# A change to a kernel

A Trainium2 kernel in raw Bass. Each change is traced through the code before it is run; then its result is given, and at the end why.

## The inputs

From the reference program:

~~~python
D_MODEL = 1024
BATCH = 1
SEQ = 512
DEPTH = 1
DEC_BATCH = 1
DEC_SEQ = 2048
PAST_LEN = 128
HEAD_DIM = 64
N_HEADS = 8
N_KV_HEADS = 2
ATTN_W = N_HEADS * HEAD_DIM
KV_W = N_KV_HEADS * HEAD_DIM
CONV_W = D_MODEL - ATTN_W
CONV_GROUPS = 8
CONV_K = 31
WINDOW = 128
BLOCK = 128
D_FF = 2816
FFN_CONV_K = 3
IN_W = ATTN_W + 2 * KV_W + 2 * CONV_W
NEG_INF = -1e30
kernel_name = "hymba_swa_conformer_convffn_encoder"
_drawn_inputs = setup_inputs
def setup_inputs(seed: int = 0) -> dict:
    key = jax.random.key(seed)
    ks = jax.random.split(key, 20)
    f32 = jnp.float32
    nrm = lambda k, shape, s: jax.random.normal(k, shape, dtype=f32) * s
    L = DEPTH
    return {
        "x_prompt": nrm(ks[0], (BATCH, SEQ, D_MODEL), 1.0),
        "x_sample": nrm(ks[1], (DEC_BATCH, DEC_SEQ, D_MODEL), 1.0),
        "norm1_g": 1.0 + nrm(ks[2], (L, D_MODEL), 0.02),
        "w_in": nrm(ks[3], (L, D_MODEL, IN_W), D_MODEL ** -0.5),
        "q_norm_g": 1.0 + nrm(ks[4], (L, HEAD_DIM), 0.02),
        "k_norm_g": 1.0 + nrm(ks[5], (L, HEAD_DIM), 0.02),
        "attn_sink": nrm(ks[6], (L, N_HEADS), 0.5),
        "conv_dw_w": nrm(ks[7], (L, CONV_K, CONV_W), CONV_K ** -0.5),
        "conv_dw_b": nrm(ks[8], (L, CONV_W), 0.02),
        "conv_ln_g": 1.0 + nrm(ks[9], (L, CONV_W), 0.02),
        "conv_ln_b": nrm(ks[10], (L, CONV_W), 0.02),
        "w_out": nrm(ks[11], (L, D_MODEL, D_MODEL), D_MODEL ** -0.5),
        "norm2_g": 1.0 + nrm(ks[12], (L, D_MODEL), 0.02),
        "ffn_w_gate": nrm(ks[13], (L, D_MODEL, D_FF), D_MODEL ** -0.5),
        "ffn_w_up": nrm(ks[14], (L, D_MODEL, D_FF), D_MODEL ** -0.5),
        "ffn_dw_w": nrm(ks[15], (L, FFN_CONV_K, D_FF), FFN_CONV_K ** -0.5),
        "ffn_dw_b": nrm(ks[16], (L, D_FF), 0.02),
        "ffn_w_down": nrm(ks[17], (L, D_FF, D_MODEL), D_FF ** -0.5),
    }
def setup_inputs(seed=0):
    import zlib
    import numpy as np
    out = dict(_drawn_inputs(seed))
    spreads = {}
    factors = {'norm1_g': 5.109,
     'q_norm_g': 8.0,
     'k_norm_g': 8.0,
     'attn_sink': 4.739,
     'conv_dw_b': 11.722,
     'conv_ln_g': 19.151,
     'conv_ln_b': 17.843,
     'norm2_g': 4.075,
     'ffn_dw_b': 5.963}
    for name, (base, spread) in spreads.items():
        noise = np.random.default_rng([zlib.crc32(name.encode()), seed]).standard_normal(out[name].shape)
        drawn = base * np.exp(spread * noise) if base else spread * noise
        out[name] = __import__('jax').numpy.asarray(drawn.astype(out[name].dtype))
    for name, factor in factors.items():
        out[name] = (out[name] * factor).astype(out[name].dtype)
    return out
~~~

## The kernel

This version passes the check below. Parts that the changes do not touch are left out, as marked.

~~~python
from contextlib import ExitStack
import numpy as np
import concourse.bass as bass
from concourse import mybir
F32 = mybir.dt.float32
F32R = mybir.dt.float32r
ALU = mybir.AluOpType
ACT = mybir.ActivationFunctionType
P = 128
D_MODEL = 1024
PROMPT, SAMPLE = 512, 2048
TOKENS = PROMPT + SAMPLE
HEADS, KV_HEADS, HEAD_DIM = 8, 2, 64
GROUP = HEADS // KV_HEADS
ATTN_W = HEADS * HEAD_DIM
KV_W = KV_HEADS * HEAD_DIM
CONV_W = D_MODEL - ATTN_W
TAPS = 31
HALO = TAPS // 2
WINDOW = 128
D_FF = 2816
FFN_TAPS = 3
KT = D_MODEL // P
CT = CONV_W // P
FT = D_FF // P
AT = ATTN_W // P
TA = 256
STEPS = TOKENS // TA
PROJ = 2 * CT + 2 + AT
NORMED = 1 + AT
F_V, F_G = NORMED, NORMED + 1
SLOTS = 5
NORM_ROWS = NORMED * KV_HEADS
C_PICK = 2 * P
C_SPREAD = C_PICK + 2 * NORM_ROWS - KV_HEADS
C_BIAS = C_SPREAD + NORMED * P
TB = 512
CHUNKS = TOKENS // TB
BLOCKS = TB // P
UNITS = BLOCKS * KV_HEADS
BAND = 3 * P
CONV_UNITS = CHUNKS * CT
PAIR_OPS = 2 * TAPS
CONV_OPS = CONV_UNITS * TAPS
SQUARE_AFTER = (4, 5, 7, 8, 10)
GLU_AFTER = (0,)
CONV_A = (0, 0, 41, 41, 42, 46, 46, 46, 46, 40)
CONV_B_UNIT = (5, 6, 7, 7, 0)
CONV_B_OUT = (3, 3, 5, 1, 6, 3, 2, 2)
CONV_B_CHUNKS = 3
OUT_BANKS = (4, 5, 7)
PROMPT_U = PROMPT + 2 * HALO
U_COLS = PROMPT_U + SAMPLE + 2 * HALO
TC = 428
WINDOWS = 6
OUT_COLS = TC * WINDOWS
PAD_COLS = OUT_COLS + 2
PAD_SPANS = ((0, 1), (1 + PROMPT, 1), (2 + TOKENS, PAD_COLS - TOKENS - 2))
ZERO_STORES = 4 + 2 * len(PAD_SPANS)
TH = TC + 2
W_PIECE = 8
DOWN_PIECES = -(-FT // W_PIECE)
TILES_F = 2 * FT
TILES_D = KT * DOWN_PIECES
TILES_W = TILES_F + TILES_D
RING = 4
NEG = -1e30
PARAM_SPLIT = [("g1", KT), ("g2", KT), ("conv_w", CT * TAPS), ("conv_b", CT), ("ln_g", CT), ("ln_b", CT),
               ("ffn_w", FT * FFN_TAPS), ("ffn_b", FT), ("q_g", 1), ("k_g", 1), ("sink", HEADS)]
PARAM_AT = {}
PARAM_COLS = 0
# ... lines 72 to 74 left out
def padded(c):
    return 1 + TB * c + (1 if TB * c >= PROMPT else 0)
def u_window(c):
    return 0 if c == 0 else PROMPT_U + TB * (c - 1)
def u_column(t):
    return HALO + TA * t if TA * t < PROMPT else PROMPT_U + HALO + TA * t - PROMPT
def unit_last_op(unit):
    return PAIR_OPS * (unit // 2) + PAIR_OPS - 2 + unit % 2
def encoder_layer(nc, x, x_tok, w_in, w_out, w_ffn, w_down, params, consts, y):
    with ExitStack() as ctx:
        def dram(name, shape):
            return nc.dram_tensor(name, shape, F32, kind="Internal").ap()
# ... lines 87 to 93 left out
        def sb(name, shape, dt=F32):
            return ctx.enter_context(nc.sbuf_tensor(name, shape, dt))
        def pair(name, shape, dt=F32):
            return [sb(f"{name}{i}", shape, dt) for i in range(2)]
        def sem(name):
            return ctx.enter_context(nc.semaphore(name))
        bank = [ctx.enter_context(nc.psum_tensor(f"bank{i}", [P, 512], F32)) for i in range(8)]
# ... lines 101 to 113 left out
        R_QK = KT * tile_b
        R_LO = PROJ * tile_b
        R_LO2 = R_LO + KT * tile_b
        R_H1 = 2 * PROJ * tile_b
        R_SM = R_H1 + 2 * 4 * KT * TA
        R_QN = R_SM + 8 * 4 * TA + 4 * NORMED * P
        R_CV = R_QN + NORMED * 4 * TA
        conv_b = -(-4 * (TB + 2 * HALO) // 32) * 32 + 4 * TB
        R_PR = R_CV + 4 * conv_b
        place_end = R_PR + 43 * 1024
        def at(offset, name, shape, dt=F32):
            size = 4 * int(np.prod(shape[1:]))
            assert offset + size <= place_end, name
            return nc.alloc_sbuf_tensor_at(name, shape, dt, offset=base0 + offset), offset + -(-size // 32) * 32
        def run(offset, *specs):
            got = []
            for name, shape, dt in specs:
                t, offset = at(offset, name, shape, dt)
                got.append(t)
            return got
# ... lines 134 to 153 left out
        S, PT = [s0, s1], [pt0, pt1]
        xb, cat_hi, cat_lo, tmp1 = run(R_LO2, ("xb", [P, KT, TB], F32), ("cat_hi", [P, KT, TB], F32R),
                                       ("cat_lo", [P, KT, TB], F32R), ("tmp1", [P, TB], F32))
        qw, kw, bias, cc, ln_acc, wo_r0, wo_r1, ln_st = run(
            R_PR, ("qw", [P, AT, TB], F32), ("kw", [P, TB + 2 * P], F32), ("bias", [P, HEADS, BAND], F32),
            ("cc", [P, CT, TB], F32), ("ln_acc", [P, TB], F32), ("wo_r0", [P, KT * P], F32), ("wo_r1", [P, KT * P], F32),
            ("ln_st", [P, TB], F32))
# ... lines 161 to 172 left out
        def mid_hi(f):
            return mid[:, bass.ds(f * (2 * TC), TC)]
        def mid_lo(f):
            return mid[:, bass.ds(f * (2 * TC) + TC, TC)]
# ... lines 177 to 182 left out
        def col(name, i=0):
            return par[:, PARAM_AT[name] + i:PARAM_AT[name] + i + 1]
# ... lines 185 to 228 left out
        s_l = {k: sem(f"ln_{k}") for k in ("added", "sum", "mean", "centred", "squared", "sq_added", "var", "log",
                                           "scale", "scaled", "swish", "hi", "lo")}
# ... lines 231 to 240 left out
        s_t = sem("probs_transposed")
        s_pt = sem("probsT_copied")
# ... lines 243 to 273 left out
        def proj_bank(n):
            return bank[n % SLOTS][:, 0:TA]
        spread_bank = [bank[7], bank[5]]
        block = ctx.enter_context(nc.Block())
        def kts(c, n):
            first = n == 0 and c in (0, 1)
            last = n == BLOCKS - 1 and c in (0, CHUNKS - 1)
            return [k for k in range(3) if not (k == 0 and first) and not (k == 2 and last)]
        def band_blocks(c):
            return (1 if c in (0, 1) else 0), BLOCKS + 2 - (1 if c in (0, CHUNKS - 1) else 0)
        def unit_of(U):
            c, u = divmod(U, UNITS)
            n, g = divmod(u, KV_HEADS)
            return c, n, g, kts(c, n)
        t_seq = {}
        for U in range(UNITS * CHUNKS):
            for kt in unit_of(U)[3]:
                t_seq[U, kt] = len(t_seq)
        def t_end(U):
            return t_seq[U, unit_of(U)[3][-1]] + 1
        @block.sync
        def _(sp):
            def load_x(t):
                if t >= 2:
                    sp.wait_ge(s_hf, KT * (t - 1))
                sp.dma_start(xs[t % 2][:], x[:, :, TA * t:TA * (t + 1)]).then_inc(s_x[t % 2], 16)
            def load_xt(t):
                if t >= 1:
                    sp.wait_ge(s_hlo, t)
                sp.dma_start(xt, x_tok[t]).then_inc(s_xt, 16)
            def store_qk(t, m):
                M = NORMED * t + m
                sp.wait_ge(s_qn, M + 1)
                dst = k_d if m == 0 else q_d[m - 1]
                sp.dma_start(dst[:, TA * t:TA * (t + 1)], qk[m][:]).then_inc(s_qst[m], 16)
            def store_u(t, j):
                sp.wait_ge(s_u, CT * t + j + 1)
                sp.dma_start(u_d[j, :, u_column(t):u_column(t) + TA], ub[j % 2][:]).then_inc(s_ust[j % 2], 16)
            def load_qk(c):
                if c > 0:
                    sp.wait_ge(s_qk, GROUP * UNITS * c)
                else:
                    for m in range(NORMED):
                        sp.wait_ge(s_qst[m], 16 * (STEPS - 1))
                sp.dma_start(qw[:], q_d.rearrange("t p n -> p t n")[:, :, TB * c:TB * (c + 1)]).then_inc(s_qkl, 16)
                n0, n1 = band_blocks(c)
                t0 = BLOCKS * c - 1
                sp.dma_start(kw[:, P * n0:P * n1], k_d[:, P * (t0 + n0):P * (t0 + n1)]).then_inc(s_qkl, 16)
            def load_v(c):
                if c > 0:
                    sp.wait_ge(s_pv, UNITS * c)
                n0, n1 = band_blocks(c)
                t0 = BLOCKS * c - 1
                sp.dma_start(vw[:, n0:n1, :], v_d[t0 + n0:t0 + n1].rearrange("n p d -> p n d")).then_inc(s_vl, 16)
            def load_cc(c):
                for j in range(CT):
                    sp.wait_ge(s_cst[j], 16 * (c + 1))
                if c > 0:
                    sp.wait_ge(s_l["lo"], c)
                sp.dma_start(cc[:], c_d.rearrange("j p n -> p j n")[:, :, TB * c:TB * (c + 1)]).then_inc(s_cc, 16)
            def load_wo(o):
                if o >= 2:
                    sp.wait_ge(s_wolo, o - 1)
                sp.dma_start(wo_raw[o % 2][:], w_out[o].rearrange("p k n -> p (k n)")).then_inc(s_wor[o % 2], 16)
            def load_weight(n, slot, src):
                sp.wait_ge(s_flo, n + 1)
                sp.dma_start(wraw[slot][:], src).then_inc(s_rw[slot], 16)
            load_xt(0)
# ... lines 342 to 395 left out
            for o in range(2, KT):
                load_wo(o)
            for c in range(CHUNKS):
                if c + 1 < CHUNKS:
                    load_cc(c + 1)
                    load_qk(c + 1)
                    load_v(c + 1)
                else:
                    sp.wait_ge(s_pv, UNITS * CHUNKS)
                    sp.wait_ge(s_l["lo"], CHUNKS)
                    for i in range(4):
                        sp.wait_ge(s_cst[i], 16 * CHUNKS)
                    sp.wait_ge(s_h2st[0], 16 * KT // 2)
                    sp.wait_ge(s_h2st[1], 16 * KT // 2)
                    sp.wait_ge(s_zst, 16 * ZERO_STORES)
                    sp.dma_start(hw_raw[:], h2_d.rearrange("k p n -> p k n")[:, :, 0:TH]).then_inc(s_hw, 16)
                    for n in range(2):
                        sp.dma_start(wraw[n][:], w_ffn[n]).then_inc(s_rw[n], 16)
                sp.wait_ge(s_x2, KT * (c + 1))
                sp.dma_start(x2_d.rearrange("k p n -> p k n")[:, :, padded(c):padded(c) + TB], xb[:]) \
                  .then_inc(s_x2st, 16)
                if c + 1 == CHUNKS:
                    sp.wait_ge(s_wo, KT * CHUNKS)
                    for n in range(2, 2 * RING):
                        load_weight(n, n % RING, w_ffn[n])
                for k in range(KT):
                    sp.wait_ge(s_h2, KT * c + k + 1)
                    sp.dma_start(h2_d[k, :, padded(c):padded(c) + TB], tmp[k % 2][:]).then_inc(s_h2st[k % 2], 16)
                if c + 1 < CHUNKS:
                    sp.wait_ge(s_x2st, 16 * (c + 1))
                    sp.dma_start(xb[:], x[:, :, TB * (c + 1):TB * (c + 2)]).then_inc(s_xb, 16)
            sp.wait_ge(s_x2st, 16 * CHUNKS)
            for i in range(2):
                sp.wait_ge(s_h2st[i], 16 * KT // 2 * CHUNKS)
            for w in range(WINDOWS):
                base = TILES_W * w
# ... lines 432 to 474 left out
        def _(act):
            def token_squares(t):
                act.wait_ge(s_xt, 16 * (t + 1))
                for b in range(TA // P):
                    nc.scalar.activation(xt[:, b, :], xt[:, b, :], ACT.Square,
                                         accum_out=t_ss[t % 2][:, b:b + 1]).then_inc(s_tsq, 1)
            def token_root(t):
                act.wait_ge(s_tsq, TA // P * (t + 1))
                if t >= 2:
                    act.wait_ge(s_trs, t - 1)
                nc.scalar.activation(t_rt[t % 2][:], t_ss[t % 2][:], ACT.Sqrt, bias=eps[:, 0:1],
                                     scale=1.0 / D_MODEL).then_inc(s_trt, 1)
            def h_high(t):
                act.wait_ge(s_hf, KT * (t + 1))
                if t >= 2:
                    act.wait_ge(s_pj, PROJ * (t - 1))
                if t == 1:
                    act.wait_ge(s_wlo, PROJ)
                nc.scalar.activation(h_hi[t % 2][:], hb[:], ACT.Copy).then_inc(s_hhi, 1)
            def qk_square(t, m):
                M = NORMED * t + m
                act.wait_ge(s_pj, PROJ * t + m + 1)
                if M >= 2:
                    act.wait_ge(s_qss, M - 1)
                if t > 0:
                    act.wait_ge(s_qst[m], 16 * t)
                nc.scalar.activation(qk[m][:], proj_bank(PROJ * t + m), ACT.Copy).then_inc(s_qc, 1)
                nc.scalar.activation(q_sq[M % 2][:], proj_bank(PROJ * t + m), ACT.Square).then_inc(s_qs, 1)
            def qk_root(t):
                act.wait_ge(s_qss, NORMED * (t + 1))
                if t > 0:
                    act.wait_ge(s_qri, t)
                nc.scalar.activation(q_root[0:NORM_ROWS, :], bank[5][0:NORM_ROWS, 0:TA], ACT.Sqrt,
                                     bias=eps[0:NORM_ROWS, 0:1], scale=1.0 / HEAD_DIM).then_inc(s_qrt, 1)
            def ln_mean(c):
                act.wait_ge(s_l["sum"], c + 1)
                if c > 0:
                    act.wait_ge(s_l["scaled"], c)
                nc.scalar.activation(ln_st[:], bank[6][:], ACT.Copy, scale=1.0 / CONV_W).then_inc(s_l["mean"], 1)
            def ln_squares(c, half):
                act.wait_ge(s_l["centred"], c + 1)
                if c == 0 and not half:
                    for m in range(NORMED):
                        act.wait_ge(s_qst[m], 16 * STEPS)
                for j in (2 * half, 2 * half + 1):
                    if half:
                        act.wait_ge(s_l["sq_added"], (CT - 1) * c + 1)
                    elif c > 1:
                        act.wait_ge(s_h2st[j], 16 * KT // 2 * (c - 1))
                    elif c == 0 and j == 1:
                        act.wait_ge(s_qsp, NORMED * STEPS)
                    nc.scalar.activation(tmp[j % 2][:], cc[:, j, :], ACT.Square).then_inc(s_l["squared"], 1)
            def ln_scale(c):
                act.wait_ge(s_l["var"], c + 1)
                nc.scalar.activation(ln_st[:], bank[6][:], ACT.Ln, bias=eps[:, 1:2],
                                     scale=1.0 / CONV_W).then_inc(s_l["log"], 1)
                act.wait_ge(s_l["log"], c + 1)
                nc.scalar.activation(ln_st[:], ln_st[:], ACT.Exp, scale=-0.5).then_inc(s_l["scale"], 1)
            def ln_swish(c):
                act.wait_ge(s_l["scaled"], c + 1)
                for j in range(CT):
                    nc.scalar.activation(cc[:, j, :], cc[:, j, :], ACT.Silu, bias=col("ln_b", j),
                                         scale=col("ln_g", j)).then_inc(s_l["swish"], 1)
            def ln_high(c):
                act.wait_ge(s_l["swish"], CT * (c + 1))
                if c > 0:
                    act.wait_ge(s_wo, KT * c)
                nc.scalar.activation(cat_hi[:, AT:KT, :], cc[:], ACT.Copy).then_inc(s_l["hi"], 1)
            def wo_high(o):
                act.wait_ge(s_wor[o % 2], 16 * (o // 2 + 1))
                nc.scalar.activation(wo_hi[:, o].rearrange("p k n -> p (k n)"), wo_raw[o % 2][:], ACT.Copy) \
                  .then_inc(s_wohi, 1)
            act.wait_ge(s_set, 4)
            token_squares(0)
            act.wait_ge(s_wr[0], 16)
            nc.scalar.activation(win_hi[:, 0].rearrange("p k n -> p (k n)"), w_raw[0], ACT.Copy).then_inc(s_whi, 1)
            token_root(0)
            for f in range(1, PROJ):
                if f == 3:
                    h_high(0)
                act.wait_ge(s_wr[f % 4], 16 * (f // 4 + 1))
                nc.scalar.activation(win_hi[:, f].rearrange("p k n -> p (k n)"), w_raw[f % 4], ACT.Copy) \
                  .then_inc(s_whi, 1)
                if f in SQUARE_AFTER:
                    qk_square(0, SQUARE_AFTER.index(f))
            token_squares(1)
            for t in range(STEPS):
# ... lines 562 to 565 left out
                if t > 0:
                    act.wait_ge(s_u, CT * t)
                nc.scalar.activation(v_raw[:], proj_bank(PROJ * t + F_V), ACT.Copy).then_inc(s_vr, 1)
                qk_root(t)
                if not last:
# ... lines 571 to 573 left out
                if t > 0:
                    act.wait_ge(s_vst, 16 * t)
                nc.scalar.activation(vb[:], bank[6][:, TA:2 * TA], ACT.Copy).then_inc(s_v, 1)
                for j in range(CT):
                    n = PROJ * t + F_G + 2 * j + 1
# ... lines 579 to 594 left out
            def exps(U):
                act.wait_ge(s_nm, U + 1)
                if U >= 2:
                    act.wait_ge(s_dn, U - 1)
                ks = unit_of(U)[3]
                for t in range(GROUP):
                    s_ = S[U % 2][:, t, P * ks[0]:P * (ks[-1] + 1)]
                    nc.scalar.activation(s_, s_, ACT.Exp, bias=nm4[U % 2][:, t:t + 1],
                                         accum_out=rs4[U % 2][:, t:t + 1]).then_inc(s_ex, 1)
                act.wait_ge(s_es, U + 1)
                nc.scalar.activation(ee4[U % 2][:], es4[U % 2][:], ACT.Exp).then_inc(s_ee, 1)
            def normalise(U):
                act.wait_ge(s_ri, U + 1)
                ks = unit_of(U)[3]
                for t in range(GROUP):
                    p_ = S[U % 2][:, t, P * ks[0]:P * (ks[-1] + 1)]
                    nc.scalar.activation(p_, p_, ACT.Copy, scale=ri4[U % 2][:, t:t + 1]).then_inc(s_p, 1)
            def copy_t(U):
                if U >= 2:
                    act.wait_ge(s_pv, U - 1)
                for kt in unit_of(U)[3]:
                    act.wait_ge(s_t, t_seq[U, kt] + 1)
                    nc.scalar.activation(PT[U % 2][:, kt, :], bank[4 + t_seq[U, kt] % 2][:], ACT.Copy) \
                      .then_inc(s_pt, 1)
            def attn_high(U):
                c, n, g, _ = unit_of(U)
                act.wait_ge(s_pv, U + 1)
                if c > 0 and n == 0:
                    act.wait_ge(s_wo, KT * c)
                rows = slice(HEAD_DIM * g, HEAD_DIM * (g + 1))
                nc.scalar.activation(cat_hi[rows, 0:AT, P * n:P * (n + 1)],
                                     bank[7][rows, :].rearrange("p (t q) -> p t q", t=AT), ACT.Copy) \
                  .then_inc(s_ahi, 1)
            def norm2_scale(c):
                act.wait_ge(s_n2m, c + 1)
                nc.scalar.activation(n2_rs[:], bank[6][:], ACT.Ln, bias=eps[:, 0:1],
                                     scale=1.0 / D_MODEL).then_inc(s_n2l, 1)
                act.wait_ge(s_n2l, c + 1)
                nc.scalar.activation(n2_rs[:], n2_rs[:], ACT.Exp, scale=-0.5).then_inc(s_n2s, 1)
            def weight_high(n, slot, turn):
                act.wait_ge(s_rw[slot], 16 * (turn + 1))
                act.wait_ge(s_used, n + 1)
                nc.scalar.activation(whi[slot][:], wraw[slot][:], ACT.Copy).then_inc(s_fhi, 1)
            def window_high(w):
                act.wait_ge(s_hw, 16 * (w + 1))
                if w > 0:
                    act.wait_ge(s_used, RING + TILES_W * (w - 1) + TILES_F)
                nc.scalar.activation(hw_hi[:], hw_raw[:], ACT.Copy).then_inc(s_hwhi, 1)
            exps(0)
            exps(1)
            normalise(0)
            for c in range(CHUNKS):
                for u in range(UNITS):
                    U = UNITS * c + u
                    if u > 0:
                        attn_high(U - 1)
                    copy_t(U)
                    if u + 1 < UNITS:
                        normalise(U + 1)
                    if u + 2 < UNITS:
                        exps(U + 2)
                    if c == 0:
                        wo_high(u)
                    elif u == 1:
                        norm2_scale(c - 1)
                    if c == 0 and u == 2:
                        ln_swish(0)
                    if u == 4:
                        ln_high(c)
                attn_high(UNITS * c + UNITS - 1)
                more = c + 1 < CHUNKS
                for o in range(KT):
                    n = KT * c + o
                    act.wait_ge(s_x2, n + 1)
                    if o >= 2:
                        act.wait_ge(s_n2a, (KT - 1) * c + max(o - 2, 1))
                    elif c == 0:
                        act.wait_ge(s_wolo, KT)
                    else:
# ... lines 674 to 696 left out
            def gate_up(w, i, s):
                base, turns = TILES_W * w, TILES_W // RING * w
                J = FT * w + 2 * i + s
                for r in range(2):
                    tile = 2 * s + 2 + r
                    weight_high(base + 4 * i + tile, tile % RING, turns + i + tile // RING)
                act.wait_ge(s_used, RING + base + 4 * i + 2 * s + 1)
                act.wait_ge(s_c3, J + 1)
                nc.scalar.activation(gb[s][:], bank[s][:, 0:TH], ACT.Copy).then_inc(s_gb, 1)
                act.wait_ge(s_c3, J + 3)
                nc.scalar.activation(cv[s][:], cv[s][:], ACT.Silu).then_inc(s_sl, 1)
                act.wait_ge(s_m, J + 3)
                nc.scalar.activation(mid_hi(2 * i + s), mb[s][:], ACT.Copy).then_inc(s_mhi, 1)
            gate_up(0, 0, 0)
            norm2_scale(CHUNKS - 1)
            gate_up(0, 0, 1)
            for w in range(WINDOWS):
                base = TILES_W * w
                turns = TILES_W // RING * w
                with act.Fori(1 if w == 0 else 0, FT // 2) as i:
                    for s in range(2):
                        gate_up(w, i, s)
                for o in range(KT):
                    for s in range(DOWN_PIECES):
                        n = TILES_F + DOWN_PIECES * o + s + 2
                        if base + n < TILES_W * WINDOWS:
                            weight_high(base + n, n % RING, turns + n // RING)
                    if o == 2 and w + 1 < WINDOWS:
                        window_high(w + 1)
        @block.vector
        def _(dve):
            def conv_ops(first, count):
                for m in range(first, min(first + count, CONV_OPS)):
                    two, r = divmod(m, PAIR_OPS)
                    tap, unit = r // 2, 2 * two + r % 2
                    j = unit % CT
                    win, acc = conv_win[unit % 4], conv_acc[unit % 4]
                    w_tap = par[:, PARAM_AT["conv_w"] + TAPS * j + tap:PARAM_AT["conv_w"] + TAPS * j + tap + 1]
                    if tap == 0:
                        dve.wait_ge(s_win[unit % 4], 16 * (unit // 4 + 1))
                        if unit >= 4:
                            dve.wait_ge(s_cst[unit % 4], 16 * (unit // 4))
                        nc.vector.tensor_scalar(acc[:], win[:, 0:TB], w_tap, col("conv_b", j), ALU.mult, ALU.add) \
                          .then_inc(s_cv, 1)
                    else:
                        dve.wait_ge(s_cv, m - 1)
                        nc.vector.scalar_tensor_tensor(acc[:], win[:, tap:tap + TB], w_tap, acc[:],
                                                       ALU.mult, ALU.add).then_inc(s_cv, 1)
            def conv_slot(t, i, slots):
                lo, hi = CONV_A[t] * i // slots, CONV_A[t] * (i + 1) // slots
                conv_ops(sum(CONV_A[:t]) + lo, hi - lo)
# ... lines 748 to 752 left out
            def w_low(f):
                dve.wait_ge(s_whi, f + 1)
                nc.vector.tensor_tensor(win_lo[:, f].rearrange("p k n -> p (k n)"), w_raw[f % 4],
                                        win_hi[:, f].rearrange("p k n -> p (k n)").bitcast(F32), ALU.subtract) \
                  .then_inc(s_wlo, 1)
            def norm_h(t):
                dve.wait_ge(s_nst, t + 1)
                dve.wait_ge(s_x[t % 2], 16 * (t // 2 + 1))
                if t > 0:
                    dve.wait_ge(s_hlo, t)
                for k in range(KT):
                    nc.vector.scalar_tensor_tensor(hb[:, k, :], xs[t % 2][:, k, :], col("g1", k), bank[6][:, 0:TA],
                                                   ALU.mult, ALU.mult).then_inc(s_hf, 1)
            def h_low(t):
                dve.wait_ge(s_hhi, t + 1)
                nc.vector.tensor_tensor(h_lo[t % 2][:], hb[:], h_hi[t % 2][:].bitcast(F32), ALU.subtract) \
                  .then_inc(s_hlo, 1)
            def token_inverse(t):
                dve.wait_ge(s_trt, t + 1)
                if t >= 2:
                    dve.wait_ge(s_nst, t - 1)
                nc.vector.reciprocal(t_rs[t % 2][:], t_rt[t % 2][:]).then_inc(s_trs, 1)
            def qk_inverse(t):
                dve.wait_ge(s_qrt, t + 1)
                if t > 0:
                    dve.wait_ge(s_qsp, NORMED * t)
                nc.vector.reciprocal(q_inv[0:NORM_ROWS, :], q_root[0:NORM_ROWS, :]).then_inc(s_qri, 1)
            def qk_norm(t, m):
                M = NORMED * t + m
                dve.wait_ge(s_qc, M + 1)
                dve.wait_ge(s_qsp, M + 1)
                nc.vector.scalar_tensor_tensor(qk[m][:], qk[m][:], col("k_g") if m == 0 else qg[:, 0:1],
                                               spread_bank[m % 2][:, 0:TA], ALU.mult, ALU.mult).then_inc(s_qn, 1)
            def glu(t, j):
                g = CT * t + j
                dve.wait_ge(s_sig, g + 1)
                if g >= 2:
                    dve.wait_ge(s_ust[j % 2], 16 * (g // 2))
                nc.vector.tensor_tensor(ub[j % 2][:], proj_bank(PROJ * t + F_G + 2 * j), sig[j % 2][:], ALU.mult) \
                  .then_inc(s_u, 1)
            def ln_add(c):
                dve.wait_ge(s_cc, 16 * (c + 1))
                if c > 0:
                    dve.wait_ge(s_l["var"], c)
                nc.vector.tensor_tensor(ln_acc[:], cc[:, 0, :], cc[:, 1, :], ALU.add).then_inc(s_l["added"], 1)
                for j in range(2, CT):
                    dve.wait_ge(s_l["added"], (CT - 1) * c + j - 1)
                    nc.vector.tensor_tensor(ln_acc[:], ln_acc[:], cc[:, j, :], ALU.add).then_inc(s_l["added"], 1)
            def ln_centre(c):
                dve.wait_ge(s_l["mean"], c + 1)
                nc.vector.tensor_tensor(cc[:], cc[:], ln_st[:].rearrange("p (o n) -> p o n", o=1)
                                        .to_broadcast([P, CT, TB]), ALU.subtract).then_inc(s_l["centred"], 1)
            def ln_add_squares(c, half):
                n = (CT - 1) * c
                if not half:
                    dve.wait_ge(s_l["squared"], CT * c + 2)
                    nc.vector.tensor_tensor(ln_acc[:], tmp[0][:], tmp[1][:], ALU.add).then_inc(s_l["sq_added"], 1)
                else:
                    for j in (2, 3):
                        dve.wait_ge(s_l["squared"], CT * c + j + 1)
                        dve.wait_ge(s_l["sq_added"], n + j - 1)
                        nc.vector.tensor_tensor(ln_acc[:], ln_acc[:], tmp[j % 2][:], ALU.add) \
                          .then_inc(s_l["sq_added"], 1)
            def ln_apply(c):
                dve.wait_ge(s_l["scale"], c + 1)
                nc.vector.tensor_tensor(cc[:], cc[:], ln_st[:].rearrange("p (o n) -> p o n", o=1)
                                        .to_broadcast([P, CT, TB]), ALU.mult).then_inc(s_l["scaled"], 1)
            def ln_low(c):
                dve.wait_ge(s_l["hi"], c + 1)
                nc.vector.tensor_tensor(cat_lo[:, AT:KT, :], cc[:], cat_hi[:, AT:KT, :].bitcast(F32), ALU.subtract) \
                  .then_inc(s_l["lo"], 1)
            w_low(0)
            token_inverse(0)
            w_low(1)
            norm_h(0)
            w_low(2)
            h_low(0)
            for f in range(3, PROJ):
                w_low(f)
            slots = 14
# ... lines 833 to 867 left out
            def add_bias(U):
                c, n, g, ks = unit_of(U)
                cols = slice(P * ks[0], P * (ks[-1] + 1))
                if U >= 2:
                    dve.wait_ge(s_t, t_end(U - 2))
                if U == 0:
                    dve.wait_ge(s_bias, 16)
                    dve.wait_ge(s_pj, PROJ * STEPS)
                for t in range(GROUP):
                    dve.wait_ge(s_qk, GROUP * U + t + 1)
                    nc.vector.tensor_tensor_reduce(out=S[U % 2][:, t, cols], in0=bank[t][:, cols],
                                                   in1=bias[:, GROUP * g + t, cols], scale=1.0, scalar=NEG,
                                                   op0=ALU.add, op1=ALU.max, accum_out=mx[U % 2][:, t:t + 1]) \
                      .then_inc(s_sb, 1)
                sink = par[:, PARAM_AT["sink"] + GROUP * g:PARAM_AT["sink"] + GROUP * (g + 1)]
                dve.wait_ge(s_sb, GROUP * (U + 1))
                nc.vector.tensor_tensor(m4[U % 2][:], mx[U % 2][:], sink, ALU.max).then_inc(s_m4, 1)
                dve.wait_ge(s_m4, U + 1)
                nc.vector.tensor_scalar(nm4[U % 2][:], m4[U % 2][:], -1.0, None, ALU.mult).then_inc(s_nm, 1)
                nc.vector.tensor_tensor(es4[U % 2][:], sink, m4[U % 2][:], ALU.subtract).then_inc(s_es, 1)
            def invert_sums(U):
                dve.wait_ge(s_ex, GROUP * (U + 1))
                dve.wait_ge(s_ee, U + 1)
                nc.vector.tensor_tensor(dn4[U % 2][:], rs4[U % 2][:], ee4[U % 2][:], ALU.add).then_inc(s_dn, 1)
                dve.wait_ge(s_dn, U + 1)
                nc.vector.reciprocal(ri4[U % 2][:], dn4[U % 2][:]).then_inc(s_ri, 1)
            def attn_low(U):
                c, n, g, _ = unit_of(U)
                rows = slice(HEAD_DIM * g, HEAD_DIM * (g + 1))
                dve.wait_ge(s_ahi, U + 1)
                nc.vector.tensor_tensor(cat_lo[rows, 0:AT, P * n:P * (n + 1)],
                                        bank[7][rows, :].rearrange("p (t q) -> p t q", t=AT),
                                        cat_hi[rows, 0:AT, P * n:P * (n + 1)].bitcast(F32), ALU.subtract) \
                  .then_inc(s_alo, 1)
            def wo_low(o):
                dve.wait_ge(s_wohi, o + 1)
                nc.vector.tensor_tensor(wo_lo[:, o].rearrange("p k n -> p (k n)"), wo_raw[o % 2][:],
                                        wo_hi[:, o].rearrange("p k n -> p (k n)").bitcast(F32), ALU.subtract) \
                  .then_inc(s_wolo, 1)
            def norm2_add(c, o):
                n = (KT - 1) * c + o
                dve.wait_ge(s_x2q, KT * c + o + 1)
                if o == 1:
                    if c > 0:
                        dve.wait_ge(s_n2m, c)
                    nc.vector.tensor_tensor(n2_acc[:], sq[0][:], sq[1][:], ALU.add).then_inc(s_n2a, 1)
                else:
                    dve.wait_ge(s_n2a, n - 1)
                    nc.vector.tensor_tensor(n2_acc[:], n2_acc[:], sq[o % 2][:], ALU.add).then_inc(s_n2a, 1)
            def norm2_apply(c, ks):
                dve.wait_ge(s_n2s, c + 1)
                for k in ks:
                    n = KT * c + k
                    if n >= 2:
                        dve.wait_ge(s_h2st[k % 2], 16 * (n // 2))
                    nc.vector.scalar_tensor_tensor(tmp[k % 2][:], xb[:, k, :], col("g2", k), n2_rs[:],
                                                   ALU.mult, ALU.mult).then_inc(s_h2, 1)
            def weight_low(n, slot):
                dve.wait_ge(s_fhi, n + 1)
                nc.vector.tensor_tensor(wlo[slot][:], wraw[slot][:], whi[slot][:].bitcast(F32), ALU.subtract) \
                  .then_inc(s_flo, 1)
            def window_low(w):
                dve.wait_ge(s_hwhi, w + 1)
                nc.vector.tensor_tensor(hw_lo[:], hw_raw[:], hw_hi[:].bitcast(F32), ALU.subtract).then_inc(s_hwlo, 1)
            add_bias(0)
            add_bias(1)
# ... lines 934 to 936 left out
            invert_sums(0)
            conv_at = sum(CONV_A)
            for c in range(CHUNKS):
                more = c + 1 < CHUNKS
                for u in range(UNITS):
                    U = UNITS * c + u
                    if u + 1 < UNITS:
                        invert_sums(U + 1)
                    if u > 0:
                        attn_low(U - 1)
                    if u + 2 < UNITS:
                        add_bias(U + 2)
                    conv_ops(conv_at, CONV_B_UNIT[c])
                    conv_at += CONV_B_UNIT[c]
                    if c == 0:
                        wo_low(u)
                    elif 2 <= u < 6:
                        norm2_apply(c - 1, (2 * u - 4, 2 * u - 3))
                    if u == 6:
                        ln_low(c)
                attn_low(UNITS * c + UNITS - 1)
                for o in range(KT):
                    n = KT * c + o
                    dve.wait_ge(s_wo, n + 1)
                    if o == 0:
                        dve.wait_ge(s_xb, 16 * (c + 1))
                    nc.vector.tensor_tensor(xb[:, o, :], bank[OUT_BANKS[n % 3]][:], xb[:, o, :], ALU.add) \
                      .then_inc(s_x2, 1)
                    if o >= 2:
# ... lines 966 to 992 left out
            def gate_up(w, i, s):
                base = TILES_W * w
                J = FT * w + 2 * i + s
                taps = [ffn_w_ap[:, bass.ds((2 * i + s) * FFN_TAPS + r, 1)] for r in range(FFN_TAPS)]
                b_ = par[:, bass.ds(2 * i + s + PARAM_AT["ffn_b"], 1)]
                for r in range(2):
                    tile = 2 * s + 2 + r
                    weight_low(base + 4 * i + tile, tile % RING)
                dve.wait_ge(s_gb, J + 3)
                dve.wait_ge(s_m, J + 1)
                nc.vector.tensor_scalar(cv[s][:], gb[s][:, 0:TC], taps[0], b_, ALU.mult, ALU.add).then_inc(s_c1, 1)
                dve.wait_ge(s_c1, J + 1)
                nc.vector.scalar_tensor_tensor(cv[s][:], gb[s][:, 1:TC + 1], taps[1], cv[s][:],
                                               ALU.mult, ALU.add).then_inc(s_c2, 1)
                dve.wait_ge(s_c2, J + 1)
                nc.vector.scalar_tensor_tensor(cv[s][:], gb[s][:, 2:TC + 2], taps[2], cv[s][:],
                                               ALU.mult, ALU.add).then_inc(s_c3, 1)
                dve.wait_ge(s_sl, J + 1)
                dve.wait_ge(s_used, RING + base + 4 * i + 2 * s + 2)
                dve.wait_ge(s_mlo, J + 1)
                nc.vector.tensor_tensor(mb[s][:], bank[2 + s][:, 0:TC], cv[s][:], ALU.mult).then_inc(s_m, 1)
                dve.wait_ge(s_mhi, J + 1)
                nc.vector.tensor_tensor(mid_lo(2 * i + s), mb[s][:], mid_hi(2 * i + s).bitcast(F32), ALU.subtract) \
                  .then_inc(s_mlo, 1)
# ... lines 1017 to 1022 left out
            norm2_apply(CHUNKS - 1, range(KT // 2, KT))
            dve.wait_ge(s_x2st, 16 * CHUNKS)
            for i in range(2):
                dve.wait_ge(s_h2st[i], 16 * KT // 2 * CHUNKS)
            for w in range(WINDOWS):
                base = TILES_W * w
# ... lines 1029 to 1046 left out
        def _(pe):
            def spread_scale(t):
                pe.wait_ge(s_trs, t + 1)
                pe.wait_ge(s_v, t)
                if t > 0:
                    pe.wait_ge(s_hf, KT * t)
                for b in range(TA // P):
                    mm = nc.tensor.matmul(bank[6][:, P * b:P * (b + 1)], t_rs[t % 2][:, b:b + 1].to_broadcast([P, P]),
                                          ident[:], start=True, stop=True)
                mm.then_inc(s_nst, 1)
            def bank_free(n):
                t, f = divmod(n, PROJ)
                if f < NORMED:
                    pe.wait_ge(s_qs, NORMED * t + f + 1)
                elif f == F_V:
                    pe.wait_ge(s_vr, t + 1)
                elif (f - F_G) % 2 == 0:
                    pe.wait_ge(s_u, CT * t + (f - F_G) // 2 + 1)
                else:
                    pe.wait_ge(s_sig, CT * t + (f - F_G) // 2 + 1)
# ... lines 1067 to 1081 left out
            def transpose_v(t):
                pe.wait_ge(s_vr, t + 1)
                pe.wait_ge(s_hf, KT * (t + 1))
                for b in range(TA // P):
                    mm = nc.tensor.transpose(bank[6][:, TA + P * b:TA + P * (b + 1)], v_raw[:, P * b:P * (b + 1)], ident[:])
                mm.then_inc(s_vt, 1)
            def qk_sum(t, m):
                pe.wait_ge(s_qs, NORMED * t + m + 1)
                if m == 0 and t > 0:
                    pe.wait_ge(s_qn, NORMED * t)
                at0 = NORM_ROWS - KV_HEADS * (m + 1)
                nc.tensor.matmul(bank[5][0:NORM_ROWS, 0:TA], pick[:, at0:at0 + NORM_ROWS], q_sq[(NORMED * t + m) % 2][:],
                                 start=(m == 0), stop=(m == NORMED - 1)).then_inc(s_qss, 1)
            def qk_spread(t, m):
                M = NORMED * t + m
                pe.wait_ge(s_qri, t + 1)
                if M >= 2:
                    pe.wait_ge(s_qn, M - 1)
                nc.tensor.matmul(spread_bank[m % 2][:, 0:TA],
                                 spread[0:NORM_ROWS, P * m:P * (m + 1)], q_inv[0:NORM_ROWS, :],
                                 start=True, stop=True).then_inc(s_qsp, 1)
            def ln_sum(c):
                pe.wait_ge(s_l["added"], (CT - 1) * (c + 1))
                if c == 0:
                    pe.wait_ge(s_hf, KT * STEPS)
                    pe.wait_ge(s_v, STEPS)
                elif c > 1:
                    pe.wait_ge(s_n2l, c - 1)
                nc.tensor.matmul(bank[6][:], ones[:], ln_acc[:], start=True, stop=True).then_inc(s_l["sum"], 1)
            def ln_var(c):
                pe.wait_ge(s_l["sq_added"], (CT - 1) * (c + 1))
                pe.wait_ge(s_l["mean"], c + 1)
                nc.tensor.matmul(bank[6][:], ones[:], ln_acc[:], start=True, stop=True).then_inc(s_l["var"], 1)
            pe.wait_ge(s_par, 32)
            spread_scale(0)
# ... lines 1117 to 1153 left out
            def transposes(U):
# ... lines 1155 to 1159 left out
                for kt in ks:
                    i = t_seq[U, kt]
                    if i >= 2:
                        pe.wait_ge(s_pt, i - 1)
                    for t in range(GROUP):
                        pe.wait_ge(s_p, GROUP * U + t + 1)
                        mm = nc.tensor.transpose(bank[4 + i % 2][:, P * t:P * (t + 1)],
                                                 S[U % 2][:, t, P * kt:P * (kt + 1)], ident[:])
                    mm.then_inc(s_t, 1)
            def values(U):
                c, n, g, ks = unit_of(U)
                if U > 0:
                    pe.wait_ge(s_alo, U)
                if U % UNITS == 0:
                    pe.wait_ge(s_vl, 16 * (c + 1))
                for kt in ks:
                    pe.wait_ge(s_pt, t_seq[U, kt] + 1)
                    mm = nc.tensor.matmul(bank[7][:], vw[:, n + kt, :], PT[U % 2][:, kt, :],
                                          start=(kt == ks[0]), stop=(kt == ks[-1]))
                mm.then_inc(s_pv, 1)
            def norm2_sum(c):
                pe.wait_ge(s_n2a, (KT - 1) * (c + 1))
                if c + 1 < CHUNKS:
                    pe.wait_ge(s_l["log"], c + 2)
                nc.tensor.matmul(bank[6][:], ones[:], n2_acc[:], start=True, stop=True).then_inc(s_n2m, 1)
            scores(0)
            scores(1)
            for c in range(CHUNKS):
                for u in range(UNITS):
                    U = UNITS * c + u
                    transposes(U)
                    if u == 1 and c > 0:
                        norm2_sum(c - 1)
                    if u + 2 < UNITS:
                        scores(U + 2)
                    values(U)
                if c == CHUNKS - 1:
                    pe.sem_inc(s_used, RING)
                for o in range(KT):
                    n = KT * c + o
                    if c == 0:
                        pe.wait_ge(s_wolo, o + 1)
                    if o == 0:
                        pe.wait_ge(s_l["lo"], c + 1)
                    if o < 3:
                        pe.wait_ge(s_pt, t_end(UNITS * (c + 1) - 1))
                        pe.wait_ge(s_alo, UNITS * (c + 1))
                    if o >= 3:
                        pe.wait_ge(s_x2, n - 2)
                    i = 0
                    for k in range(KT):
                        for l, r in ((wo_hi, cat_hi), (wo_hi, cat_lo), (wo_lo, cat_hi)):
                            mm = nc.tensor.matmul(bank[OUT_BANKS[n % 3]][:], l[:, o, k, :], r[:, k, :],
                                                  start=(i == 0), stop=(i == 3 * KT - 1))
                            i += 1
                    mm.then_inc(s_wo, 1)
                    if c + 1 < CHUNKS:
                        if o == 1:
                            ln_sum(c + 1)
# ... lines 1219 to 1225 left out
            def gate(w, i, s):
                J, base = FT * w + 2 * i + s, TILES_W * w
                pe.wait_ge(s_flo, base + 4 * i + 2 * s + 1 + RING)
                pe.wait_ge(s_gb, J + 1)
                x_ = 0
                for k in range(KT):
                    for l, r in passes:
                        mm = nc.tensor.matmul(bank[s][:, 0:TH], l[2 * s][:, k, :], r[:, k, :],
                                              start=(x_ == 0), stop=(x_ == 3 * KT - 1))
                        x_ += 1
                mm.then_inc(s_used, 1)
# ... lines 1237 to 1278 left out
def constants():
    ones = np.ones((P, P), np.float32)
    pick = np.zeros((P, 2 * NORM_ROWS - KV_HEADS), np.float32)
    pick[:, NORM_ROWS - KV_HEADS:NORM_ROWS] = np.kron(np.eye(KV_HEADS), np.ones((HEAD_DIM, 1)))
    spread = np.zeros((P, NORMED * P), np.float32)
    spread[:NORM_ROWS] = np.kron(np.eye(NORM_ROWS), np.ones((1, HEAD_DIM)))
    dist = np.abs(np.arange(P)[:, None] + P - np.arange(BAND)[None, :]).astype(np.float32)
    slopes = np.array([2.0 ** (-8.0 * (h + 1) / HEADS) for h in range(HEADS)], np.float32)
    bias = np.where(dist[:, None, :] <= WINDOW, -slopes[None, :, None] * dist[:, None, :], np.float32(NEG))
    return np.concatenate([ones, np.eye(P, dtype=np.float32), pick, spread, bias.reshape(P, -1).astype(np.float32)], 1)
def weight_tiles(w):
    k, n = w.shape
    return w.reshape(k // P, P, n // P, P).transpose(2, 1, 0, 3)
def by_partition(v):
    v = v.reshape(*v.shape[:-1], v.shape[-1] // P, P)
    return np.moveaxis(np.moveaxis(v, -1, 0), -1, 1).reshape(P, -1)
def kernel(**inputs):
# ... lines 1296 to 1312 left out
    packed = {
# ... lines 1314 to 1319 left out
        "q_g": np.tile(i["q_norm_g"][0], 2)[:, None], "k_g": np.tile(i["k_norm_g"][0], 2)[:, None],
        "sink": np.tile(i["attn_sink"][0], (P, 1)),
# ... lines 1322 to 1329 left out
    args = [nc.dram_tensor(name, a.shape, mybir.dt.from_np(a.dtype), kind="ExternalInput").ap()
            for name, a in arrays.items()]
    y = nc.dram_tensor("y_t", (KT, P, OUT_COLS), F32, kind="ExternalOutput").ap()
# ... lines 1333 to 1339 left out
~~~

## The check

Each version is built for the chip and then run in the instruction-level simulator with its race detector on. The run must end, and the outputs must be finite and agree with the reference within bounds. A version can fail by a data race, a semaphore race, a deadlock, NaN or inf, wrong values, a read of memory that it has not written, or a refusal by the build. The simulator fills memory that was never written with NaN and refuses most reads of bytes that still belong to an earlier tile.

## Change 1, to the kernel above

~~~diff
--- before.py
+++ after.py
@@ -44,8 +44,9 @@
 CONV_OPS = CONV_UNITS * TAPS
 SQUARE_AFTER = (4, 5, 7, 8, 10)
 GLU_AFTER = (0,)
-CONV_A = (0, 0, 41, 41, 42, 46, 46, 46, 46, 40)
-CONV_B_UNIT = (5, 6, 7, 7, 0)
+CONV_A = (0, 0, 41, 41, 42, 47, 47, 47, 47, 41)
+CONV_B_UNITS = ((5, 5, 5, 5, 5, 5, 5, 5), (8, 7, 5, 5, 5, 5, 6, 7), (8, 7, 6, 5, 5, 5, 6, 8),
+                (8, 8, 6, 6, 6, 6, 6, 6), (0,) * 8)
 CONV_B_OUT = (3, 3, 5, 1, 6, 3, 2, 2)
 CONV_B_CHUNKS = 3
 OUT_BANKS = (4, 5, 7)
@@ -329,7 +330,7 @@
                 for j in range(CT):
                     sp.wait_ge(s_cst[j], 16 * (c + 1))
                 if c > 0:
-                    sp.wait_ge(s_l["lo"], c)
+                    sp.wait_ge(s_l["lo"], CT * c)
                 sp.dma_start(cc[:], c_d.rearrange("j p n -> p j n")[:, :, TB * c:TB * (c + 1)]).then_inc(s_cc, 16)
             def load_wo(o):
                 if o >= 2:
@@ -402,7 +403,7 @@
                     load_v(c + 1)
                 else:
                     sp.wait_ge(s_pv, UNITS * CHUNKS)
-                    sp.wait_ge(s_l["lo"], CHUNKS)
+                    sp.wait_ge(s_l["lo"], CT * CHUNKS)
                     for i in range(4):
                         sp.wait_ge(s_cst[i], 16 * CHUNKS)
                     sp.wait_ge(s_h2st[0], 16 * KT // 2)
@@ -535,11 +536,11 @@
                 for j in range(CT):
                     nc.scalar.activation(cc[:, j, :], cc[:, j, :], ACT.Silu, bias=col("ln_b", j),
                                          scale=col("ln_g", j)).then_inc(s_l["swish"], 1)
-            def ln_high(c):
-                act.wait_ge(s_l["swish"], CT * (c + 1))
+            def ln_high(c, j):
+                act.wait_ge(s_l["swish"], CT * c + j + 1)
                 if c > 0:
                     act.wait_ge(s_wo, KT * c)
-                nc.scalar.activation(cat_hi[:, AT:KT, :], cc[:], ACT.Copy).then_inc(s_l["hi"], 1)
+                nc.scalar.activation(cat_hi[:, AT + j, :], cc[:, j, :], ACT.Copy).then_inc(s_l["hi"], 1)
             def wo_high(o):
                 act.wait_ge(s_wor[o % 2], 16 * (o // 2 + 1))
                 nc.scalar.activation(wo_hi[:, o].rearrange("p k n -> p (k n)"), wo_raw[o % 2][:], ACT.Copy) \
@@ -625,10 +626,11 @@
                 nc.scalar.activation(cat_hi[rows, 0:AT, P * n:P * (n + 1)],
                                      bank[7][rows, :].rearrange("p (t q) -> p t q", t=AT), ACT.Copy) \
                   .then_inc(s_ahi, 1)
-            def norm2_scale(c):
+            def norm2_log(c):
                 act.wait_ge(s_n2m, c + 1)
                 nc.scalar.activation(n2_rs[:], bank[6][:], ACT.Ln, bias=eps[:, 0:1],
                                      scale=1.0 / D_MODEL).then_inc(s_n2l, 1)
+            def norm2_scale(c):
                 act.wait_ge(s_n2l, c + 1)
                 nc.scalar.activation(n2_rs[:], n2_rs[:], ACT.Exp, scale=-0.5).then_inc(s_n2s, 1)
             def weight_high(n, slot, turn):
@@ -651,16 +653,18 @@
                     copy_t(U)
                     if u + 1 < UNITS:
                         normalise(U + 1)
+                    if u == 2 and c > 0:
+                        norm2_scale(c - 1)
                     if u + 2 < UNITS:
                         exps(U + 2)
                     if c == 0:
                         wo_high(u)
                     elif u == 1:
-                        norm2_scale(c - 1)
+                        norm2_log(c - 1)
                     if c == 0 and u == 2:
                         ln_swish(0)
-                    if u == 4:
-                        ln_high(c)
+                    if u >= UNITS - CT:
+                        ln_high(c, u - (UNITS - CT))
                 attn_high(UNITS * c + UNITS - 1)
                 more = c + 1 < CHUNKS
                 for o in range(KT):
@@ -708,6 +712,7 @@
                 act.wait_ge(s_m, J + 3)
                 nc.scalar.activation(mid_hi(2 * i + s), mb[s][:], ACT.Copy).then_inc(s_mhi, 1)
             gate_up(0, 0, 0)
+            norm2_log(CHUNKS - 1)
             norm2_scale(CHUNKS - 1)
             gate_up(0, 0, 1)
             for w in range(WINDOWS):
@@ -817,10 +822,10 @@
                 dve.wait_ge(s_l["scale"], c + 1)
                 nc.vector.tensor_tensor(cc[:], cc[:], ln_st[:].rearrange("p (o n) -> p o n", o=1)
                                         .to_broadcast([P, CT, TB]), ALU.mult).then_inc(s_l["scaled"], 1)
-            def ln_low(c):
-                dve.wait_ge(s_l["hi"], c + 1)
-                nc.vector.tensor_tensor(cat_lo[:, AT:KT, :], cc[:], cat_hi[:, AT:KT, :].bitcast(F32), ALU.subtract) \
-                  .then_inc(s_l["lo"], 1)
+            def ln_low(c, j):
+                dve.wait_ge(s_l["hi"], CT * c + j + 1)
+                nc.vector.tensor_tensor(cat_lo[:, AT + j, :], cc[:, j, :], cat_hi[:, AT + j, :].bitcast(F32),
+                                        ALU.subtract).then_inc(s_l["lo"], 1)
             w_low(0)
             token_inverse(0)
             w_low(1)
@@ -946,14 +951,15 @@
                         attn_low(U - 1)
                     if u + 2 < UNITS:
                         add_bias(U + 2)
-                    conv_ops(conv_at, CONV_B_UNIT[c])
-                    conv_at += CONV_B_UNIT[c]
+                    conv_ops(conv_at, CONV_B_UNITS[c][u])
+                    conv_at += CONV_B_UNITS[c][u]
                     if c == 0:
                         wo_low(u)
                     elif 2 <= u < 6:
                         norm2_apply(c - 1, (2 * u - 4, 2 * u - 3))
-                    if u == 6:
-                        ln_low(c)
+                    if u > UNITS - CT:
+                        ln_low(c, u - (UNITS - CT) - 1)
+                ln_low(c, CT - 1)
                 attn_low(UNITS * c + UNITS - 1)
                 for o in range(KT):
                     n = KT * c + o
@@ -1200,7 +1206,7 @@
                     if c == 0:
                         pe.wait_ge(s_wolo, o + 1)
                     if o == 0:
-                        pe.wait_ge(s_l["lo"], c + 1)
+                        pe.wait_ge(s_l["lo"], CT * (c + 1))
                     if o < 3:
                         pe.wait_ge(s_pt, t_end(UNITS * (c + 1) - 1))
                         pe.wait_ge(s_alo, UNITS * (c + 1))
~~~

### Trace

1. Hunks in order.
 - Constants: `CONV_A` changes from (…,46,46,46,46,40) to (…,47,47,47,47,41). `CONV_B_UNIT` becomes a table `CONV_B_UNITS` of 5 rows by 8. `CONV_B_OUT` and `CONV_B_CHUNKS` stay.
 - sync `load_cc`: the wait on `s_l["lo"]` goes from c to CT*c.
 - sync last-chunk branch: CHUNKS becomes CT*CHUNKS.
 - act `ln_high(c, j)`: one cc column block per call, into `cat_hi[:, AT + j, :]`, one `hi` each.
 - act `norm2_scale` is split into `norm2_log` (reads bank[6], writes `n2_rs`) and `norm2_scale` (Exp).
 - act unit loop: `norm2_scale(c-1)` at u == 2 before `exps`, `norm2_log(c-1)` at u == 1, `ln_high` at u = 4..7.
 - act tail: `norm2_log` before `norm2_scale`.
 - vector `ln_low(c, j)`: per block, one `lo` each.
 - vector unit loop: table lookups for the conv counts, `ln_low` at u = 5, 6, 7 and once after the loop.
 - tensor: the `lo` wait becomes CT*(c+1).

2. Conv counts. `CONV_UNITS = CHUNKS * CT` = 5*4 = 20, and `CONV_OPS` = 20*31 = 620. Old supply: sum(CONV_A) = 41+41+42+184+40 = 348. The units gave 8*(5+6+7+7+0) = 200. `CONV_B_OUT` sums to 3+3+5+1+6+3+2+2 = 25, and with `CONV_B_CHUNKS = 3` gives 75. The total is 623, which is 3 over and clipped by `min(first + count, CONV_OPS)`. Without all 75 the old kernel would have fallen short (548), so three rounds of 25 fit the passing code closely.

3. New supply. CONV_A: 41+41+42 = 124, plus 4*47 = 188, plus 41, is 353. The rows: 40; 8+7+5+5+5+5+6+7 = 48; 8+7+6+5+5+5+6+8 = 50; 8+8+6*6 = 52; 0. They add to 190. So 353 + 190 + 75 = 618. This is 2 below 620. `conv_ops` clips only above, and `conv_at` advances by the table values, so nothing printed emits ops 618 and 619.

4. What are ops 618 and 619? `two, r = divmod(618, 62)` gives (9, 60): tap 30, unit 18. Op 619 is tap 30 of unit 19. These are the last ops of the last two units, as `unit_last_op(18)` = 558+60 = 618 and `unit_last_op(19)` = 619 confirm. Every increment of `s_cv` comes from `conv_ops`, so `s_cv` would end at 618.

5. Who needs them? The stores of units 18 and 19 into `c_d` are not printed; `unit_last_op` is printed and exists to name the op a unit ends on. A store that waits for its unit's last op needs `s_cv` at 619 and 620. Then `load_cc(4)` executes `sp.wait_ge(s_cst[j], 16 * (c + 1))` = 80 for j = 2 and 3, which are units 18 and 19 (18 % 4 = 2). Only four stores per accumulator would have landed, 64. The sync queue would stop there in chunk 3, before `load_qk(4)`; `ln_add(4)` would wait on `s_cc` at 80 and PE on `s_l["added"]`.

6. Could the missing two be issued elsewhere? `conv_at = sum(CONV_A)` is assigned after the prologue, so earlier ops are exactly the CONV_A share. The vector out-loop (lines 966 to 992) is left out, and the use of `CONV_B_OUT` sits there; it is unchanged by the diff. A catch-all in it is not visible. Chunk 4's row is 0, and by then the fifth chunk's LN must already have been summed (`ln_sum(c + 1)` at o == 1 of chunk 3), so the ops must come no later than the early out-loop of chunk 3. The printed lines show no such call.

7. Earlier LN deadlines: chunk 2 needs 372 ops before the out stage of chunk 1; supply is 353+40+25+48 = 466. Chunk 3 needs 496; supply is 353+40+25+48+25+50 = 541. Both are met; only the end falls short.

8. Does CONV_A shift a window too early? Cumulative new: 124, 171, 218, 265, 312, 353 after t = 4..9. Ops 310 and 311 (first taps of units 10, 11) move from t = 9 to the end of t = 8. Their chunk 2 window ends at token 1550, inside step t = 6. `conv_win[2]` was last used by unit 6, ending at op 246. Data and slot are available. The position of `load_window` in its queue is left out, so that order cannot be confirmed.

9. `ln_high`/`ln_low` split. For c = 0, `hi` runs 1..4 and `ln_low(0, j)` waits j+1. Act issues block 0 at its u = 4, and vector reads it at u = 5; block 3 comes at act's u = 7 ahead of `attn_high(7)`, and vector takes it before `attn_low(7)`. No cycle: act's u = 4 needs `exps(U+2)` from `add_bias(6)`, which vector issues in u = 4. For c = 4, `hi` and `lo` end at 20, and the waits CT*(c+1) = 20 match. Each column block is compared with its own cat_hi bytes, so shapes [P, 512] agree.

10. `cc` reuse: `load_cc(c+1)` waits `lo` at 4*(c+1); each `lo` follows the `hi` of the same block, so ACT reads are covered too. `cat_hi` rewrite still waits `s_wo` at KT*c. `cat_lo` rewrite follows that through `hi`. These close.

11. norm2 split. PE's `norm2_sum(c-1)` is after `transposes` at u = 1; act logs at the end of u = 1. At u = 2 act does `copy_t`, `normalise(U+1)`, then Exp. Vector's u = 2 issues `invert_sums(3)`, `attn_low(1)` and `add_bias(4)` before `norm2_apply` waits on `s_n2s`. `normalise(3)` needs only `s_ri`, already issued. `s_n2l` still guards `n2_rs` between Ln and Exp. No race and no cycle.

12. New operands: ScalarE and VectorE work on SBUF slices starting at partition 0, unit step; nothing new for space.

13. Weighing. The waits, splits and buffer reuse hold. The conv budget of 618 against 620 is the one fault, and on the printed lines it is certain on every schedule: the last two units never get their last tap, the completion of their stores never comes, and `load_cc(4)` waits for ever. A catch-all or a different use of `CONV_B_OUT` in the left-out lines is the only escape. If a store did not wait for the last op, the result would be wrong values (tap 30 missing) or, if it were not ordered behind the earlier taps either, a data race instead. The forecast is a deadlock.

Verdict before the run: it deadlocks (chance of passing: 24 in 100).

### Result

The version deadlocked.

~~~text
DeadlockException: Deadlock detected!
simulate(): machine quiescent with 5 timeline(s) still parked — deadlock:
  The program has branches, so an instruction said to be still to come may never run.
  Core 0: PL is stuck at I-1377 (DMACopy, kernel.py:466): conv_step_done (Sem145) is 618 and must be >= 619. Everything found on this core that adds to it has run; DVE I-6884 (TensorScalarPtr, kernel.py:748) is the last in program order.
  Core 0: ACT is stuck at I-2985 (EventSemaphore, just before kernel.py:679): x2_ready (Sem188) is 25 and must be >= 26. DVE I-6902 (TensorTensor, kernel.py:969) would add 1, but comes 4 instructions after I-6895, where DVE is stuck; 14 more instructions would add to it.
  Core 0: PE is stuck at I-14439 (EventSemaphore, just before kernel.py:1116): ln_added (Sem159) is 12 and must be >= 15. DVE I-6896 (TensorTensor, kernel.py:802) would add 1, but comes 1 instruction after I-6895, where DVE is stuck; 2 more instructions would add to it.
  Core 0: SP is stuck at I-550 (EventSemaphore, just before kernel.py:334): conv_stored2 (Sem148) is 64 and must be >= 80. PL I-1377 (DMACopy, kernel.py:466) would add 16, but PL is stuck at it.
  Core 0: DVE is stuck at I-6895 (EventSemaphore, just before kernel.py:802): conv_loaded (Sem157) is 64 and must be >= 80. SP I-551 (DMACopy, kernel.py:334) would add 16, but comes 1 instruction after I-550, where SP is stuck.
~~~

## Trying a fix

Steps 3 to 5 found it: `conv_step_done` rests at 618 where the store waits for 619, and `conv_stored2` at 64 of 80 holds `load_cc(4)`. The repair must supply ops 618 and 619. Chunk 3's last unit does so without moving any earlier op.

~~~diff
--- before.py
+++ after.py
@@ -47,5 +47,5 @@
 CONV_A = (0, 0, 41, 41, 42, 47, 47, 47, 47, 41)
 CONV_B_UNITS = ((5, 5, 5, 5, 5, 5, 5, 5), (8, 7, 5, 5, 5, 5, 6, 7), (8, 7, 6, 5, 5, 5, 6, 8),
-                (8, 8, 6, 6, 6, 6, 6, 6), (0,) * 8)
+                (8, 8, 6, 6, 6, 6, 6, 8), (0,) * 8)
 CONV_B_OUT = (3, 3, 5, 1, 6, 3, 2, 2)
 CONV_B_CHUNKS = 3
~~~

The supply becomes 353 + 192 + 75 = 620, exactly `CONV_OPS`, so units 18 and 19 get tap 30 before chunk 3's out stage, where `ln_add(4)` needs them. Both ops use windows and accumulators already in use, so space is unchanged. The remaining risk is chunk 4, whose per-block layer norm and final `norm2_log` had not yet run. Their counts close at 20 and 5, which makes a pass likely. Chance of passing: 91 in 100.

The patched version passed the check.

The run confirms that a supply of 620 ends the deadlock and that chunk 4 completes with correct values; the patched version was not run on a chip. The patch cures the fault, adds no wait and gives up no part of the change. An earlier `CONV_B_UNITS` entry or the last `CONV_A` entry could supply the two ops too, but would move later ops forward.

## Why change 1 failed

A wait for at least a count can end only if the increments issued reach that count. The rule comes from the code: every increment of `s_cv` comes from `conv_ops`, whose `min(first + count, CONV_OPS)` cuts a surplus and never fills a shortage. The kernel before the change was protected by a supply of 348 + 200 + 75 = 623. A chip would hang too, as the Trainium skill's "Debugging Trainium Hangs" lists unsatisfiable semaphore waits as a cause of hangs (not run on a chip).

The trace in hindsight. Steps 3 to 5 decided it, and both runs bear them out. Step 2 inferred from the old surplus of 3 that `CONV_B_OUT` runs three times, since its use is left out; the failing run's final count confirms the 75. Step 5's store wait also rested on unprinted lines and is confirmed by the Pool copy's wait. Step 6's doubt about a catch-all is settled: everything that adds to the semaphore had run. Step 8's `load_window` order stays unseen, and neither run reports a fault there. The trace named no second fault, and the patched version showed none. The chance of 24 left room for those left-out lines.

To carry over. When a fixed stream of operations is redistributed over hand-written count tables, sum all the tables against the total: a clip absorbs a surplus, but a shortfall leaves the last operations unissued, so a wait for them never ends.
